# A change to a kernel

A Trainium2 kernel in raw Bass. Each change is traced through the code before it is run; then its result is given, and at the end why.

## The inputs

From the reference program:

~~~python
D_MODEL = 1024
BATCH = 1
SEQ = 256
DEPTH = 1
D_MIX = D_MODEL
HEAD_DIM = 64
SB_HEADS = 8
SB_WIDTH = SB_HEADS * HEAD_DIM
SG_HEADS = 8
SG_WIDTH = SG_HEADS * HEAD_DIM
D_IN = 3 * SB_WIDTH + 2 * SG_WIDTH
CHUNK = 128
Q_BLOCK = 128
N_GROUPS = 4
EXPERTS_PER_GROUP = 8
TOP_K = 2
D_EXPERT = 512
EPS = 1e-6
DA_HEADS = 4
DA_DIM = 64
NSA_HEADS = 8
NSA_GROUPS = 2
NSA_DIM = 64
NSA_CMP_BLOCK = 32
NSA_SEL_BLOCK = 64
NSA_TOPN = 16
NSA_WINDOW = 512
NSA_CMP_HIDDEN = 256
MEM_LEN = 256
CA_HEADS = 4
CA_DIM = 128
PEER_HEADS = 8
PEER_NKEYS = 128
PEER_EXPERTS = PEER_NKEYS * PEER_NKEYS
PEER_DKEY = 256
PEER_TOPK = 16
PEER_CHUNK = 128
DA_QK = DA_HEADS * 2 * DA_DIM
DA_V = DA_HEADS * 2 * DA_DIM
NSA_Q = NSA_HEADS * NSA_DIM
NSA_KV = 6 * NSA_GROUPS * NSA_DIM
NSA_G = NSA_HEADS * 3
IN_SIZES = (DA_QK, DA_QK, DA_V, NSA_Q, NSA_KV, NSA_G, D_MODEL, D_MODEL)
IN_TOTAL = DA_QK * 2 + DA_V + NSA_Q + NSA_KV + NSA_G + 2 * D_MODEL
_drawn_inputs = setup_inputs
def setup_inputs(seed=0):
    out = dict(first_inputs(seed))
    for name, value in second_inputs(seed + 1).items():
        if name != "x":
            out[name + "_2"] = value
    return out
def setup_inputs(seed=0):
    import zlib
    import numpy as np
    out = dict(_drawn_inputs(seed))
    spreads = {}
    factors = {'sg_norm_g': 4.612,
     'b_spatial': 3.265,
     'sb_out_norm_g': 3.105,
     'sg_out_norm_g': 3.976,
     'ffn_norm_g': 2.678,
     'b_router_group': 4.22,
     'b_router_expert': 4.327,
     'norm_mix_2': 4.17,
     'diff_subln_2': 5.756,
     'nsa_cmp_pos_2': 3.514,
     'nsa_ck_w1_2': 2.689,
     'nsa_ck_w2_2': 2.679,
     'norm_cross_2': 8.0,
     'norm_mem_2': 8.0,
     'norm_ffn_2': 45.961,
     'norm_final_2': 8.027}
    for name, (base, spread) in spreads.items():
        noise = np.random.default_rng([zlib.crc32(name.encode()), seed]).standard_normal(out[name].shape)
        drawn = base * np.exp(spread * noise) if base else spread * noise
        out[name] = __import__('jax').numpy.asarray(drawn.astype(out[name].dtype))
    for name, factor in factors.items():
        out[name] = (out[name] * factor).astype(out[name].dtype)
    return out
~~~

## The kernel

This version passes the check below. Parts that the changes do not touch are left out, as marked.

~~~python
from contextlib import ExitStack
import concourse.bass as bass
from concourse import mybir
F32 = mybir.dt.float32
F32R = mybir.dt.float32r
U32 = mybir.dt.uint32
ALU = mybir.AluOpType
ACT = mybir.ActivationFunctionType
AX = mybir.AxisListType.X
EPS = 1e-6
SLOTS = 64
LOWS_BEFORE_SUB = 45
TURN, TAKE = 50, 52
D = 1024
NC_CONST = dict(ident=128, tri=128, neg=128, m01=128, negu=128, neg1=128, one=128, dist=384, cmpb=128, cmpv=16,
# ... lines 16 to 19 left out
class Steps:
    def __init__(self, sem, names):
        self.sem, self.names, self.count = sem, list(names), 0
        self.value = {n: i + 1 for i, n in enumerate(self.names)}
        assert len(self.value) == len(self.names)
    def up(self, name):
        assert self.names[self.count] == name, (self.names[self.count], name)
        self.count += 1
        return self.sem, 1
    def at(self, name):
        return self.sem, self.value[name]
    def end(self):
        return self.sem, len(self.names)
class Own:
    def __init__(self, sem):
        self.sem, self.count = sem, 0
    def up(self):
        self.count += 1
        return self.sem, 1
    def at(self):
        return self.sem, self.count
class Bump:
    def __init__(self, t, lo, hi):
        self.t, self.at, self.hi = t, lo, hi
# ... lines 44 to 46 left out
        assert self.at <= self.hi, (self.at, self.hi)
        return a.rearrange(s, **kw) if s else a
def split_steps(u):
    return [f"{u}.{k}" for k in range(4)]
def program(nc, x, const, small, rows, w_in, w_sp, w_out, w_r, w_gate, w_up, w_down, mem, w_in2, ck1, ck2,
            w_a, w_b, w_out2, w_cq, w_ckv, w_co, w_pq, subk, peer_u, peer_v, fin2, out):
    with ExitStack() as ctx:
        place = {}
        def sb(name, shape, dt=F32):
            t = ctx.enter_context(nc.sbuf_tensor(name, shape, dt))
            place[name] = nc.sbuf_base - 4 * shape[1]
            return t
        def rounded(name, over, at, n):
            return nc.alloc_sbuf_tensor_at(name, [128, n], F32R, offset=place[over] + 4 * at)
        def sem(name):
            return ctx.enter_context(nc.semaphore(name))
        AR = sb("AR", [128, 8 * 4096])
        Wk = sb("Wk", [128, 9216])
        Hs = sb("Hs", [128, 2 * D])
        XSs = sb("XSs", [128, 2 * D])
        NTs = sb("NTs", [128, 8 * 256])
        CO = sb("CO", [128, sum(NC_CONST.values())])
# ... lines 69 to 74 stand in the diff
        def parts(t, widths):
            at, d = 0, {}
            for k, n in widths.items():
                d[k] = t[:, at:at + n]
                at += n
            return d
        co, sm, rw = parts(CO, NC_CONST), parts(SM, NC_SMALL), parts(RW, NC_ROWS)
        ident = co["ident"]
        H = Hs[:, :].rearrange("p (t d) -> p t d", t=2)
        XS = XSs[:, :].rearrange("p (t d) -> p t d", t=2)
        XZ = AR[:, 7 * 4096:7 * 4096 + 2048].rearrange("p (t d) -> p t d", t=2)
        NT = NTs[:, :].rearrange("p (c t) -> p c t", c=8)
        WR = Wk[:, 8900:9188].rearrange("p (c n) -> p c n", c=8)
        HI = [rounded(f"HI{i}", "AR", (4 + i) * 4096, 4096) for i in range(2)]
        LO = [rounded(f"LO{i}", "AR", i * 4096, 4096) for i in range(4)]
        XHt, XLt = rounded("XH", "XSs", 0, 2048), rounded("XL", "NTs", 0, 2048)
        X2 = tuple(v[:, :].rearrange("p (c t) -> p c t", c=8) for v in (XHt, XLt))
        def P(b, n=1):
            return PSt[:, b * 512:(b + n) * 512]
        def bc(ap, shape):
            return ap.broadcast_to(shape)
        def rows8(w):
# ... lines 97 to 100 left out
        ring = [sem(f"ring{i}") for i in range(7)]
# ... lines 102 to 104 left out
        for n, (name, src) in enumerate((("in0", w_in[0]), ("in1", w_in[1]), ("in2", w_in[2]), ("in4", w_in[4]),
# ... lines 106 to 111 left out
        for n, (name, src, half) in enumerate((
# ... lines 113 to 121 left out
        def raw(name):
            s = loads[name][1]
            return AR[:, s * 4096:s * 4096 + 4096] if s < 6 else Wk[:, 4800:8896]
        def load_piece(sp, name, behind=2):
# ... lines 126 to 128 left out
            src, dst = loads[name][0], raw(name)
            to = dst.rearrange("p (a n) -> p a n", a=src.shape[1]) if len(src.shape) == 3 else dst
# ... lines 131 to 137 left out
        def low_quarters(eng, name, highs, steps, quarters=range(4)):
            w, hi, lo = raw(name), HI[loads[name][2]][:, :], LO[loads[name][1]][:, :]
            for k in quarters:
                cs = slice(1024 * k, 1024 * k + 1024)
                eng.wait_ge(*highs.at(f"{name}.{k}"))
                eng.tensor_tensor(lo[:, cs], w[:, cs], hi[:, cs].bitcast(F32), ALU.subtract).then_inc(*steps.up(f"{name}.{k}"))
        def mm(pe, o, l, r, start, stop):
            return pe.matmul(o, l, r, start=start, stop=stop, skip_group_check=True)
# ... lines 146 to 186 left out
        def turn_act(act, X, gain, steps, tag, turned, name):
            for c in range(8):
                if c % 2 == 0:
                    act.wait_ge(*turned.at(f"{name}.{c // 2}"))
                act.activation(X[0][:, c, :], chunk(c), ACT.Copy, scale=1.0 if gain is None else gain[:, c:c + 1]).then_inc(
                    *steps.up(f"{tag}{c}"))
        def turn_dve(dve, X, gain, highs, steps, tag):
            for c in range(8):
                if c % 2 == 0:
                    dve.wait_ge(*highs.at(f"{tag}{c + 1}"))
                dve.scalar_tensor_tensor(X[1][:, c, :], chunk(c), 1.0 if gain is None else gain[:, c:c + 1],
                                         X[0][:, c, :].bitcast(F32), ALU.mult, ALU.subtract).then_inc(*steps.up(f"{tag}{c}"))
        def mean(dve, ss, width):
            return dve.tensor_scalar(ss, ss, 1.0 / width, EPS, ALU.mult, ALU.add)
        def square_sum(act, src, junk, ss):
            return act.activation(junk, src, ACT.Square, accum_out=ss)
        def square_sum_dve(dve, src, junk, ss):
            return dve.tensor_tensor_reduce(junk, src, src, 1.0, 0.0, ALU.mult, ALU.add, ss)
        def scaled(dve, o, i, s):
            return dve.tensor_scalar(o, i, s, None, ALU.mult)
        own, a_own = Own(sem("dve_own")), Own(sem("act_own"))
# ... lines 208 to 210 left out
        ld_x, ld_id, ld_sm, ld_co, ld_rw, ld_wr, ld_ws = (sem(f"ld_{n}") for n in ("x", "id", "sm", "co", "rw", "wr", "ws"))
        a_pe = Steps(sem("a_pe"), [*split_steps("turn"), *fours("q"), *fours("k"), "z0", "z1", "z2", *twos("v"), *twos("g"), *twos("u"),
                                   "sum0", "sum1", "sum2", "space", "pv", *split_steps("turn2"), "r00", "r01", "r10", "r11"])
        a_act = Steps(sem("a_act"), ["sq", "root", "xs0", "in0.0", "in0.1", "in0.2", *eights("x"), "in0.3", *split_steps("in1"), *fours("q"),
# ... lines 215 to 217 left out
        a_dve = Steps(sem("a_dve"), ["ss", "mean", "rstd", "xs1", "in0.0", "in0.1", *eights("x"), "in0.2", "in0.3", *split_steps("in1"),
# ... lines 219 to 222 left out
        a_pool = Steps(sem("a_pool"), ["ws"])
        wk = Bump(Wk, 0, 9200)
        w2 = Bump(AR, 6 * 4096, 8 * 4096)
        aq, ak = (wk(1024, "p (m t) -> p m t", m=4) for _ in range(2))
# ... lines 227 to 234 left out
        def mixers_sp(sp):
            sp.dma_start(H, x.rearrange("(t p) d -> p t d", p=128)).then_inc(ld_x, 16)
            sp.dma_start(CO[:, 0:128], const[:, 0:128]).then_inc(ld_id, 16)
            sp.dma_start(SM[:, :], small).then_inc(ld_sm, 16)
            load_piece(sp, "in0")
            sp.dma_start(CO[:, 128:], const[:, 128:]).then_inc(ld_co, 16)
            sp.dma_start(RW[:, 0:1536], rows).then_inc(ld_rw, 16)
# ... lines 242 to 252 left out
        def mixers_pe(pe):
# ... lines 254 to 266 left out
            for b, (kt, qt) in enumerate(blocks):
# ... lines 268 to 376 left out
        def mixers_dve(dve):
# ... lines 378 to 393 left out
            for b, (kt, qt) in enumerate(blocks):
# ... lines 395 to 398 left out
                if kt == qt:
                    v = s.rearrange("p (h t) -> p h t", h=8)
                    dve.wait_ge(*a_dve.at(f"sp{b}"))
                    dve.tensor_tensor(v, v, bc(co["m01"].unsqueeze(1), [128, 8, 128]), ALU.mult).then_inc(*a_dve.up(f"sp{b}m"))
# ... lines 403 to 410 left out
            for tt in range(2):
                t = dve.scalar_tensor_tensor(VG[:, tt, :], VG[:, tt, :], ST[:, 4 + tt:5 + tt], rw["sg"], ALU.mult, ALU.mult)
            t.then_inc(*a_dve.up("vg"))
            for b in (0, 2):
                v, zv = (t.rearrange("p (h t) -> p h t", h=8) for t in (T1[:, b * 1024:(b + 1) * 1024], P(2 * b, 2)))
                dve.wait_ge(*a_pe.at(f"sum{b}"))
                dve.tensor_tensor(v, zv, bc(co["neg"].unsqueeze(1), [128, 8, 128]), ALU.min).then_inc(*a_dve.up(f"min{b}"))
            dve.wait_ge(*a_pe.at("space"))
            dve.wait_ge(*a_act.at("u1"))
            for c in range(2):
                o = P(6, 2).rearrange("p (h c d) -> p h c d", h=8, c=2)[:, :, c, :]
                v, u = (t[:, c, a:].rearrange("p (h d) -> p h d", h=8) for t, a in ((MX, 512), (U1, 0)))
                dve.tensor_tensor(v, o, bc(sm["bsp"].unsqueeze(2), [128, 8, 64]), ALU.add).then_inc(*a_dve.up(f"mx{c}"))
                dve.wait_ge(*a_dve.at(f"mx{c}"))
                dve.tensor_tensor(v, v, u, ALU.mult).then_inc(*a_dve.up(f"mx{c}u"))
# ... lines 426 to 441 left out
        def mixers_pool(pool):
            pool.wait_ge(ld_ws, 16)
            pool.wait_ge(ld_co, 16)
            pool.tensor_tensor(WS, WS, bc(co["tri"].unsqueeze(1), [128, 8, 128]), ALU.mult).then_inc(*a_pool.up("ws"))
# ... lines 446 to 463 left out
        m_pe, m_act, m_dve = Steps(sem("m_pe"), m_pe_names), Steps(sem("m_act"), m_act_names), Steps(sem("m_dve"), m_dve_names)
        m_pool = Steps(sem("m_pool"), ["xl"])
        f_pe, f_act, f_dve = sem("f_pe"), sem("f_act"), sem("f_dve")
        f_ld = [sem(f"f_ld{i}") for i in range(3)]
        wk = Bump(Wk, 0, 4800)
        w2 = Bump(AR, 6 * 4096, 8 * 4096)
        XGH = rounded("XGH", "AR", 6 * 4096 + 6144, 2048)
# ... lines 471 to 486 left out
        PG = rounded("PG", "Wk", wk.at, 1024)[:, :].rearrange("p (b t n) -> p b t n", b=2, t=2)
        wk(1024)
        HP = wk(512, "p (b n) -> p b n", b=2)
        PT2 = rounded("PT2", "Wk", wk.at, 512)[:, :].rearrange("p (b n) -> p b n", b=2)
        wk(512)
        YH = rounded("YH", "Wk", wk.at, 1024)[:, :].rearrange("p (b n) -> p b n", b=2)
# ... lines 493 to 496 left out
        YL = rounded("YL", "AR", w2.at, 1024)[:, :].rearrange("p (b n) -> p b n", b=2)
        io = co["iota"]
        def experts_sp(sp):
            sp.wait_ge(*a_pe.at("r11"))
            for ex in range(32):
                for k, name in enumerate((f"eg{ex}", f"eu{ex}", f"ed{ex}")):
# ... lines 503 to 632 left out
        def route_dve(dve):
            steps = {
# ... lines 635 to 640 left out
                "ghot": lambda tt: dve.tensor_scalar(OG[:, tt, :], io[:, 0:4], XF[:, 0, tt, 0:1], None, ALU.is_equal),
                "gneg": lambda tt: scaled(dve, sc[:, 0, tt:tt + 1], M8[:, 0, tt, 0:1], -1.0),
                "gone": lambda tt: dve.reciprocal(sc[:, 2, tt:tt + 1], sc[:, 1, tt:tt + 1]),
                "masked": lambda tt: dve.tensor_tensor(EX[:, tt, :].rearrange("p (g n) -> p g n", g=4),
                                                       LG[:, tt, 4:36].rearrange("p (g n) -> p g n", g=4),
                                                       bc(OG[:, tt, :].unsqueeze(2), [128, 4, 8]), ALU.mult),
# ... lines 647 to 652 left out
                "share": lambda tt: dve.tensor_scalar(M8[:, 0, tt, 0:2], M8[:, 0, tt, 0:2], sc[:, 5, tt:tt + 1], sc[:, 2, tt:tt + 1],
                                                      ALU.mult, ALU.mult),
                "hot0": lambda tt: dve.tensor_scalar(OE[:, 0, tt, :], io[:, 0:8], XF[:, 1, tt, 0:1], None, ALU.is_equal),
                "hot1": lambda tt: dve.tensor_scalar(OE[:, 1, tt, :], io[:, 0:8], XF[:, 1, tt, 1:2], None, ALU.is_equal),
                "hots": lambda tt: dve.tensor_tensor(EX[:, tt, 0:8], OE[:, 0, tt, :], OE[:, 1, tt, :], ALU.add),
                "chosen": lambda tt: dve.tensor_tensor(SL[:, tt, :].rearrange("p (g n) -> p g n", g=4),
                                                       bc(EX[:, tt, 0:8].unsqueeze(1), [128, 4, 8]),
                                                       bc(OG[:, tt, :].unsqueeze(2), [128, 4, 8]), ALU.mult),
# ... lines 661 to 663 left out
                "gates": lambda tt: dve.tensor_tensor(CB[:, tt, :].rearrange("p (g n) -> p g n", g=4),
                                                      bc(EX[:, tt, 0:8].unsqueeze(1), [128, 4, 8]),
                                                      bc(OG[:, tt, :].unsqueeze(2), [128, 4, 8]), ALU.mult),
            }
            order = [*first, *second, *third]
            for k, name in enumerate(order):
# ... lines 670 to 679 left out
        def places_dve(dve, g):
            b = g % 2
            slot = bc(io[:, 0:64].unsqueeze(1), [128, 4, 64])
            for tt in range(2):
                pg = PG[:, b, tt, :].rearrange("p (e s) -> p e s", e=4)
                dve.tensor_tensor(pg, slot, bc(RK[:, tt, 4 * g:4 * g + 4].unsqueeze(2), [128, 4, 64]), ALU.is_equal).then_inc(
# ... lines 686 to 692 left out
        def experts_dve(dve):
# ... lines 694 to 711 left out
            dve.scalar_tensor_tensor(rkf, slf, -1000.0, P(0)[:, 0:64], ALU.mult, ALU.add).then_inc(*m_dve.up("rank0"))
# ... lines 713 to 720 left out
            dve.tensor_tensor(crf, crf, cbf, ALU.mult).then_inc(*m_dve.up("rest1"))
# ... lines 722 to 724 left out
            for ex in range(32):
# ... lines 726 to 733 left out
                dve.tensor_tensor(HM[:, b, :], SG[:, b, :], P(4 + b)[:, 256:512], ALU.mult).then_inc(*m_dve.up(f"h{ex}"))
# ... lines 735 to 741 left out
                dve.scalar_tensor_tensor(YL[:, b, :], P(6), SLOT_GATE[:, b:b + 1], YH[:, b, :].bitcast(F32), ALU.mult,
                                         ALU.subtract).then_inc(*m_dve.up(f"ys{ex}"))
# ... lines 744 to 748 left out
        def experts_pool(pool):
            pool.wait_ge(*m_act.at("xh"))
            pool.wait_ge(*m_pe.at("turn3"))
            pool.tensor_tensor(XHt[:, :], XSs[:, :], XGH[:, :].bitcast(F32), ALU.subtract).then_inc(*m_pool.up("xl"))
# ... lines 753 to 756 left out
        rest_places = [AR[:, 2 * 4096:3 * 4096], AR[:, 3 * 4096:4 * 4096], Wk[:, 4800:8896]]
# ... lines 758 to 761 left out
        def rest_sp(sp):
            with overflowed(sp):
                sp.wait_ge(*m_pe.at("add31"))
                for ex in range(32):
                    for k, (src, c) in enumerate(((w_gate[ex], 8), (w_up[ex], 8), (w_down[ex], 4))):
# ... lines 767 to 807 left out
        def rest_dve(dve):
            with overflowed(dve):
                for ex in range(32):
                    for tt in range(2):
                        dve.wait_ge(f_act, 4 * ex + tt + 1)
                        dve.wait_ge(f_pe, 10 * ex + 2 * tt + 2)
                        dve.scalar_tensor_tensor(RHM[:, tt, :], RSG[:, tt, :], CR[:, tt, ex:ex + 1], P(5 + 2 * tt), ALU.mult,
                                                 ALU.mult).then_inc(f_dve, 1)
# ... lines 816 to 827 left out
        def first_end_dve(dve):
# ... lines 829 to 836 left out
            for tt in range(2):
                t = dve.scalar_tensor_tensor(H[:, tt, :], H[:, tt, :], ST[:, tt:tt + 1], rw["fin1"], ALU.mult, ALU.mult)
# ... lines 839 to 853 left out
        for n in range(27):
# ... lines 855 to 858 left out
            if m is not None:
# ... lines 860 to 864 left out
            if m is not None:
                b_pe_names.append(f"turn{m}")
                b_act_names.append(f"pt{m}")
            for half in range(2):
                if half:
                    m = weighted(n - 3)
                    if m is not None:
# ... lines 872 to 888 left out
        b_dve_names += [*branch(0, ("sa", "sb", "sx")), *split_steps("kv0"), *eights("m"), *branch(1, ("sa", "sb", "sx")),
                        *split_steps("o20")]
        b_pe, b_act, b_dve = Steps(sem("b_pe"), b_pe_names), Steps(sem("b_act"), b_act_names), Steps(sem("b_dve"), b_dve_names)
        b_pool = Steps(sem("b_pool"), ["kp"])
        ld_c2 = sem("ld_c2")
        wk = Bump(Wk, 0, 9200)
        w2 = Bump(AR, 6 * 4096, 8 * 4096)
        bq, bk, qB, kV = (wk(1024, "p (m t) -> p m t", m=4) for _ in range(4))
# ... lines 897 to 904 left out
        OA = w2(1024, "p (t n) -> p t n", t=2)
# ... lines 906 to 922 left out
        MM = RW[:, :].rearrange("p (t d) -> p t d", t=2)
        MX2 = tuple(rounded(n, "AR", at, 2048)[:, :].rearrange("p (c t) -> p c t", c=8)
                    for n, at in (("MH", 6 * 4096), ("ML", 6 * 4096 + 2048)))
        junk = AR[:, 6 * 4096:6 * 4096 + 2048].rearrange("p (t d) -> p t d", t=2)
        ld_mem = sem("ld_mem")
# ... lines 928 to 946 left out
        def mixers2_pe(pe):
# ... lines 948 to 967 left out
            def piece_pe(i):
# ... lines 969 to 995 left out
                elif i == 7:
                    pe.wait_ge(*b_act.at("vc"))
                    vcb = bc(VC.rearrange("p (g d) -> p g d", g=2).unsqueeze(2), [8, 2, 4, 64])
# ... lines 999 to 1032 left out
            for n in range(27):
                if n < 24:
                    r, lq, rk, m, mk, _ = score_of(n)
# ... lines 1036 to 1040 left out
                if m is not None:
# ... lines 1042 to 1050 left out
                elif n == 15:
                    pe.wait_ge(*b_dve.at("oa"))
                    for c in range(4):
                        for tt in range(2):
                            t = tr(pe, P(4 + c // 2)[:, (c % 2) * 256 + tt * 128:(c % 2) * 256 + tt * 128 + 128],
                                   OA[:, tt, c * 128:c * 128 + 128])
                    t.then_inc(*b_pe.up("oturn"))
                m = weighted(n - 3)
                if m is not None:
# ... lines 1060 to 1088 left out
        def mixers2_act(act):
# ... lines 1090 to 1099 left out
            def evac(dst, tag, bank, scale=1.0):
                for m in range(4):
                    act.wait_ge(*b_pe.at(f"{tag}{m}"))
                    act.activation(dst[:, m, :], P(bank + m % 2)[:, 0:256], ACT.Copy, scale=scale).then_inc(*b_act.up(f"{tag}{m}"))
# ... lines 1104 to 1136 left out
            for n in range(27):
# ... lines 1138 to 1146 left out
                if m is not None:
# ... lines 1148 to 1154 left out
                elif n in (11, 12):
# ... lines 1156 to 1158 left out
                    for h in range(4):
                        t = square_sum(act, P(4 + tt)[:, h * 128:h * 128 + 128], OA[:, tt, h * 128:h * 128 + 128],
# ... lines 1161 to 1186 left out
        def mixers2_dve(dve):
# ... lines 1188 to 1199 left out
            for i in range(2):
                t = dve.tensor_tensor_reduce(S4[:, i, 0:64], lam[:, 128 * i:128 * i + 64], lam[:, 128 * i + 64:128 * i + 128], 1.0, 0.0,
                                             ALU.mult, ALU.add, lm[:, i:i + 1])
                t.then_inc(*b_dve.up(f"lam{i}"))
            dve.wait_ge(*b_act.at("lam"))
            dve.tensor_scalar(lm[:, 4:5], lm[:, 3:4], lm[:, 2:3], -0.2, ALU.subtract, ALU.add).then_inc(*own.up())
# ... lines 1206 to 1208 left out
            def piece_dve(i):
                if i == 0:
                    dve.wait_ge(*b_act.at("kv3"))
                    dve.tensor_tensor(KP[:, 0:16, :], kV[:, 0:2, :].rearrange("p g (c l) -> p (g c) l", l=32),
                                      bc(sm["pos"].unsqueeze(1), [128, 16, 32]), ALU.add).then_inc(*b_dve.up("tk"))
# ... lines 1214 to 1216 left out
                elif i == 8:
                    dve.wait_ge(*b_pe.at("spread"))
                    dve.tensor_tensor(BDV, P(6)[0:64, :], co["bd"][0:64, :], ALU.mult).then_inc(*b_dve.up("bd"))
                elif i == 10:
# ... lines 1221 to 1229 left out
                    dve.tensor_tensor(scf, scf, bc(csf[0].unsqueeze(2), [128, 16, 8]), ALU.subtract).then_inc(*b_dve.up("csub"))
                elif i == 12:
# ... lines 1232 to 1237 left out
                    dve.tensor_tensor(csf[3], csf[2], GT.rearrange("p t (h j) -> p (t h) j", j=3)[:, :, 0], ALU.mult).then_inc(
                        *b_dve.up("cgate"))
                elif i == 13:
                    for tt in range(2):
                        dve.tensor_tensor(SC[:, tt, :, :], SC[:, tt, :, :],
                                          bc(co["cmpv"][:, tt * 8:tt * 8 + 8].unsqueeze(1), [128, 8, 8]), ALU.mult).then_inc(
                            *b_dve.up(f"cval{tt}"))
                    dve.wait_ge(*b_dve.at("cval1"))
                    dve.tensor_tensor(scf, scf, bc(csf[3].unsqueeze(2), [128, 16, 8]), ALU.mult).then_inc(*b_dve.up("cw"))
            def weights(n):
                if n < 8:
# ... lines 1249 to 1257 left out
                    for tt, cs in tiles:
                        t = dve.scalar_tensor_tensor(S4[:, n % 4, cs], S4[:, n % 4, cs], den[:, n, tt:tt + 1], S4[:, (n + 1) % 4, cs],
                                                     ALU.mult, ALU.add)
                    t.then_inc(*b_dve.up(f"w{n}"))
                else:
# ... lines 1263 to 1267 left out
                    dve.tensor_tensor(den[:, n, :], den[:, n, :], GT[:, :, h * 3 + 1 + j], ALU.mult).then_inc(*b_dve.up(f"den{n}"))
# ... lines 1269 to 1272 left out
            for n in range(27):
# ... lines 1274 to 1276 left out
                if m is not None:
                    weights(m)
                if n < 24:
# ... lines 1280 to 1287 left out
                    dve.scalar_tensor_tensor(s, co["dist"], slope, P(n % 2)[:, 0:384], ALU.mult, ALU.add).then_inc(*b_dve.up(f"dist{n}"))
# ... lines 1289 to 1299 left out
                elif n == 14:
                    dve.wait_ge(*b_dve.at("orstd"))
                    for tt in range(2):
                        v, o = (t.rearrange("p (h d) -> p h d", h=4) for t in (OA[:, tt, :], P(4 + tt)))
                        t = dve.tensor_tensor(v, o, bc(ST[:, 16 + 4 * tt:20 + 4 * tt].unsqueeze(2), [128, 4, 128]), ALU.mult)
                    t.then_inc(*b_dve.up("oa"))
                elif n == 16:
                    dve.wait_ge(*b_pe.at("oturn"))
                    for c in range(4):
                        t = dve.tensor_scalar(OAT[:, c, :], P(4 + c // 2)[:, (c % 2) * 256:(c % 2) * 256 + 256], sm["g_sub"], 0.8,
                                              ALU.mult, ALU.mult)
# ... lines 1311 to 1326 left out
            def branches(tt):
                for j in range(2):
                    cs = slice(j * 512, j * 512 + 512)
                    dve.wait_ge(*b_pe.at(f"a{tt}{j}"))
                    dve.tensor_tensor(SGA[:, tt, cs], SGA[:, tt, cs], P(4 + j), ALU.mult).then_inc(*b_dve.up(f"sa{tt}{j}"))
                    dve.wait_ge(*b_pe.at(f"b{tt}{j}"))
                    dve.tensor_tensor(SGB[:, tt, cs], SGB[:, tt, cs], P(6 + j), ALU.mult).then_inc(*b_dve.up(f"sb{tt}{j}"))
                    dve.wait_ge(*b_dve.at(f"sb{tt}{j}"))
# ... lines 1335 to 1343 left out
        c_pe = Steps(sem("c_pe"), [*fours("k"), *split_steps("turnx"), "r00", "r01", "r10", "r11", *twos("v"), *split_steps("turnz"), *fours("q"), "score",
                                   *fours("turnp"), "o0", "o1", "w00", "w01", "w10", "w11"])
        c_act = Steps(sem("c_act"), [*fours("k"), *eights("x"), *split_steps("o21"), *split_steps("kv1"), "sqz", "rootz",
                                     *split_steps("cq"), *twos("v"), *eights("z"), *fours("q"), "soft", *fours("pt"),
                                     "o0", "o1", *split_steps("pq0"), *split_steps("pq1")])
        c_dve = Steps(sem("c_dve"), [*eights("x"), *split_steps("o21"), "r00", "r01", *split_steps("kv1"),
# ... lines 1350 to 1352 left out
        wk = Bump(Wk, 0, 9200)
        cqT, ckT = (wk(1024, "p (m t) -> p m t", m=4) for _ in range(2))
# ... lines 1355 to 1497 left out
                hc = 4 * ui + m
                p_pe_names.append(f"q{hc}")
                p_act_names.append(f"q{hc}")
                if m:
                    p_pe_names.append(f"key{hc - 1}")
                    p_act_names.append(f"key{hc - 1}")
            p_pe_names.append(f"key{hc}")
            p_act_names.append(f"key{hc}")
        p_pe = Steps(sem("p_pe"), [*p_pe_names, "t0", "t1", "t2"])
        p_act = Steps(sem("p_act"), [*p_act_names, "exp", "t0", "t1", "t2"])
        p_dve = Steps(sem("p_dve"), ["ss", "mean", "rstd", "xs1", *eights("x"), "ga0", "gc0", "ga1", "gc1", "ga2", "gc2", "sub", "gates"])
        p_pool = Steps(sem("p_pool"), [*split_steps("pq2"), *split_steps("pq3"), "gb0", "gl0", "gm0", "gb1", "gl1", "gm1", "gb2", "gl2", "gm2"])
        ld_sk = sem("ld_sk")
        RAW = Wk[:, 0:5120].rearrange("p (b n) -> p b n", b=5)
        TLt, THt = rounded("TL", "Wk", 0, 5120), rounded("TH", "Wk", 5120, 3072)
        TL, TH = TLt[:, :].rearrange("p (b n) -> p b n", b=5), THt[:, :].rearrange("p (b n) -> p b n", b=3)
        tile_in = [sem(f"tile_in{i}") for i in range(5)]
        t_high, t_low, did = sem("t_high"), sem("t_low"), sem("did")
        SKS = [Wk[:, at:at + 1024].rearrange("p (a n) -> p a n", a=8) for at in (5120, 7168)]
        QP = RW[:, 0:1024].rearrange("p (a t) -> p a t", a=4)
        b0 = Bump(CO, 128, 2000)
# ... lines 1519 to 1525 stand in the diff
        BS = b1(256, "p (a k) -> p a k", a=16)
        BJ = b1(256, "p (a k) -> p a k", a=16).bitcast(U32)
        BF = b1(512, "p (c a k) -> p c a k", c=2, a=16)
        DF = b1(256, "p (a k) -> p a k", a=16)
        BG = b1(256, "p (a k) -> p a k", a=16)
        II = b1(512, "p (c t n) -> p c t n", c=2, t=2)
        gs = b1(32, "p (k a) -> p k a", k=2)
        S = w2(4096, "p (a n) -> p a n", a=32)
        CA = w2(50 * 16, "p (a n) -> p a n", a=16)
        GA, GB, GC = (w2(1024, "p (t n j) -> p t n j", t=2, j=16) for _ in range(3))
        XH, XL = X2
        by_tt = lambda v: v.rearrange("p (t h) k -> p t h k", t=2)
        tsv, tfv = (v.rearrange("p (t h c) k -> p t h c k", t=2, c=2) for v in (TS, TF))
        spans = ((0, 1), (1, 2), (2, 3), (3, 4), (4, 5), (5, 8), (8, 16))
        def rows_of(v, tt, ui):
            return v[:, tt * 8 + 2 * ui:tt * 8 + 2 * ui + 2, :]
        def four(v):
            return v.rearrange("p (h k) j -> p h k j", h=2)
        def peer_sp(sp):
            for name, step in (("pq2", c_pe.at("q3")), ("pq3", c_pe.at("w11"))):
                sp.wait_ge(*step)
                load_piece(sp, name)
        def peer_pe(pe):
            pe.wait_ge(*p_act.at("xs0"))
            pe.wait_ge(*p_dve.at("xs1"))
            turn_pe(pe, XZ, p_pe, "turn")
            def keys(hc):
                m, b = hc % 4, 4 + hc % 4
                pe.wait_ge(*p_act.at(f"q{hc}"))
                if hc >= 4:
                    pe.wait_ge(*p_act.at(f"key{hc - 4}"))
# ... lines 1557 to 1559 left out
            for ui in range(4):
                lows = c_dve if ui < 2 else p_pool
                for m in range(4):
                    hc = 4 * ui + m
                    if hc >= 4:
                        pe.wait_ge(*p_act.at(f"q{hc - 4}"))
# ... lines 1566 to 1569 left out
                    if m:
                        keys(hc - 1)
                keys(hc)
        def pairs_turned_pe(pe):
            pe.wait_ge(*p_dve.at("gates"))
            bg = BG.rearrange("p (t h) k -> p t (h k)", t=2)
            for n, src in enumerate((II[:, 0], II[:, 1], bg)):
# ... lines 1577 to 1579 left out
        def peer_act(act):
# ... lines 1581 to 1583 left out
            square_sum(act, H[:, 0, :], XS[:, 0, :], ST[:, 0:1]).then_inc(*p_act.up("sq"))
            act.wait_ge(*p_dve.at("mean"))
            act.activation(ST[:, 0:2], ST[:, 0:2], ACT.Sqrt).then_inc(*p_act.up("root"))
            act.wait_ge(*p_dve.at("rstd"))
            act.activation(XZ[:, 0, :], H[:, 0, :], ACT.Copy, scale=ST[:, 0:1]).then_inc(*p_act.up("xs0"))
            turn_act(act, X2, sm["g_peer"], p_act, "x", p_pe, "turn")
            def keys(hc):
                v = S.rearrange("p (t a) n -> p t a n", t=2)[:, :, hc, :]
                act.wait_ge(*p_pe.at(f"key{hc}"))
                act.activation(v, P(4 + hc % 4)[:, 0:256].rearrange("p (t n) -> p t n", t=2), ACT.Copy).then_inc(*p_act.up(f"key{hc}"))
            for ui in range(4):
                if 1 <= ui < 3:
                    high_quarters(act, f"pq{ui + 1}", p_act)
                for m in range(4):
                    hc = 4 * ui + m
                    act.wait_ge(*p_pe.at(f"q{hc}"))
                    if hc >= 4:
                        act.wait_ge(*p_pe.at(f"key{hc - 4}"))
                    act.activation(QP[:, m, :], P(hc % 4)[:, 0:256], ACT.Copy).then_inc(*p_act.up(f"q{hc}"))
                    if m:
                        keys(hc - 1)
                keys(hc)
                if ui == 2:
                    high(act, 0)
                    high(act, 1)
        def high(act, i):
            act.wait_ge(tile_in[i % 5], 16 * (i // 5 + 1))
            if i >= 3:
                act.wait_ge(did, i - 2)
            act.activation(TH[:, i % 3], RAW[:, i % 5], ACT.Copy).then_inc(t_high, 1)
        def gates_exp_act(act):
# ... lines 1615 to 1621 stand in the diff
        def low(dve):
            i = lows_made.count
            dve.wait_ge(t_high, i + 1)
            dve.tensor_tensor(TL[:, i % 5], RAW[:, i % 5], TH[:, i % 3].bitcast(F32), ALU.subtract).then_inc(*lows_made.up())
        def top16(dve, src, vals, idx, rws, between):
            for k in (0, 8):
                for a in rws:
                    t = dve.max(vals[:, a, k:k + 8], src[:, a, :])
                t.then_inc(*own.up())
                between(dve)
                dve.wait_ge(*own.at())
                for a in rws:
                    t = dve.max_index(idx[:, a, k:k + 8], vals[:, a, k:k + 8], src[:, a, :])
                t.then_inc(*own.up())
                dve.wait_ge(*own.at())
                if k == 0:
                    for a in rws:
                        t = dve.match_replace(src[:, a, :], vals[:, a, 0:8], src[:, a, :], -3e38)
                    t.then_inc(*own.up())
                    between(dve)
                    dve.wait_ge(*own.at())
        def rows_reached(dve, ui):
# ... lines 1644 to 1646 left out
            for tt in range(2):
                p = rows_of(BF[:, 0], tt, ui).rearrange("p h k -> p (h k)")
                t = dve.tensor_tensor(GA[:, tt], bc(p.unsqueeze(2), [128, 32, 16]), bc(co["pst"].unsqueeze(1), [128, 32, 16]), ALU.is_ge)
            return t
        def row_keys(eng, ui):
            for tt in range(2):
                t = eng.tensor_tensor(four(GB[:, tt]), four(GA[:, tt]), bc(rows_of(DF, tt, ui).unsqueeze(2), [128, 2, 16, 16]), ALU.mult)
            return t
        def row_starts(eng):
            for tt in range(2):
                t = eng.tensor_tensor(GA[:, tt], GA[:, tt], bc(co["plen"].unsqueeze(1), [128, 32, 16]), ALU.mult)
# ... lines 1658 to 1660 left out
        def columns_hit(dve, ui, between):
# ... lines 1662 to 1668 left out
            dve.tensor_tensor(bq, pq, bq, ALU.subtract).then_inc(*own.up())
            dve.wait_ge(*own.at())
            for tt in range(2):
                t = dve.tensor_tensor(GC[:, tt], bc(bq[:, tt].unsqueeze(2), [128, 32, 16]),
                                      bc(co["iota"][:, 0:16].unsqueeze(1), [128, 32, 16]), ALU.is_equal)
            return t
        def column_keys(eng, ui):
            hs = slice(2 * ui, 2 * ui + 2)
            for tt in range(2):
                t = eng.tensor_tensor(four(GC[:, tt]), four(GC[:, tt]), bc(tfv[:, tt, hs, 1, :].unsqueeze(2), [128, 2, 16, 16]), ALU.mult)
# ... lines 1679 to 1681 left out
        def peer_dve(dve):
            dve.wait_ge(*c_dve.at("w11"))
            square_sum_dve(dve, H[:, 1, :], XS[:, 1, :], ST[:, 1:2]).then_inc(*p_dve.up("ss"))
            dve.wait_ge(*p_act.at("sq"))
            dve.wait_ge(*p_dve.at("ss"))
            mean(dve, ST[:, 0:2], D).then_inc(*p_dve.up("mean"))
            dve.wait_ge(*p_act.at("root"))
# ... lines 1689 to 1691 left out
            turn_dve(dve, X2, sm["g_peer"], p_act, p_dve, "x")
            for ui in range(4):
                between = low if ui >= 2 else nothing
                for half in range(2):
                    dve.wait_ge(*p_act.at(f"key{4 * ui + (2 * half + 1 if ui else 3)}"))
                    top16(dve, S, TS, TIi, [tt * 16 + 4 * ui + m for tt in range(2) for m in (2 * half, 2 * half + 1)], between)
                    if ui == 1:
                        low(dve)
                        if half == 0:
                            low(dve)
# ... lines 1702 to 1704 left out
                for a0, a1 in spans:
                    nb = 16 // (a0 + 1)
                    shape = [128, 2, a1 - a0, nb]
                    for tt in range(2):
                        dve.tensor_tensor(cav[:, tt, :, at:at + (a1 - a0) * nb].rearrange("p h (a b) -> p h a b", b=nb),
                                          bc(tsv[:, tt, hs, 0, a0:a1].unsqueeze(3), shape),
                                          bc(tsv[:, tt, hs, 1, 0:nb].unsqueeze(2), shape), ALU.add)
# ... lines 1712 to 1720 left out
                dve.tensor_tensor(dfv[:, :, :, 1:16], tfv[:, :, hs, 0, 1:16], tfv[:, :, hs, 0, 0:15], ALU.subtract)
                dve.tensor_copy(dfv[:, :, :, 0:1], tfv[:, :, hs, 0, 0:1])
                if ui:
                    dve.wait_ge(*p_pool.at(f"gl{ui - 1}"))
                    columns_hit(dve, ui - 1, between).then_inc(*p_dve.up(f"gc{ui - 1}"))
                    low(dve)
                top16(dve, CA, BS, BJ, [tt * 8 + h for tt in range(2) for h in (2 * ui, 2 * ui + 1)], low if ui else nothing)
                if ui:
                    dve.wait_ge(*p_pool.at(f"gm{ui - 1}"))
                    second_keys(dve, ui - 1)
                    low(dve)
# ... lines 1732 to 1735 left out
            low(dve)
            dve.wait_ge(*own.at())
            row_keys(dve, 3).then_inc(*own.up())
            low(dve)
            row_starts(dve).then_inc(*own.up())
            low(dve)
            dve.wait_ge(*own.at())
            columns_hit(dve, 3, low).then_inc(*own.up())
            low(dve)
            dve.wait_ge(*own.at())
            column_keys(dve, 3).then_inc(*own.up())
            low(dve)
# ... lines 1748 to 1750 left out
            dve.tensor_tensor(BG, BS, bc(BS[:, :, 0:1], [128, 16, 16]), ALU.subtract).then_inc(*p_dve.up("sub"))
            for _ in range(3):
                low(dve)
            dve.wait_ge(*p_act.at("exp"))
            dve.tensor_reduce(gs[:, 0, :], BG, AX, ALU.add).then_inc(*own.up())
            dve.wait_ge(*own.at())
            dve.reciprocal(gs[:, 1, :], gs[:, 0, :]).then_inc(*own.up())
            dve.wait_ge(*own.at())
            dve.tensor_tensor(BG, BG, bc(gs[:, 1, :].unsqueeze(2), [128, 16, 16]), ALU.mult).then_inc(*p_dve.up("gates"))
        def peer_pool(pool):
            low_quarters(pool, "pq2", p_act, p_pool)
            low_quarters(pool, "pq3", p_act, p_pool)
            for ui in range(4):
                if ui:
                    pool.wait_ge(*p_dve.at(f"gc{ui - 1}"))
                    column_keys(pool, ui - 1).then_inc(*p_pool.up(f"gm{ui - 1}"))
                if ui < 3:
                    pool.wait_ge(*p_dve.at(f"ga{ui}"))
                    row_keys(pool, ui).then_inc(*p_pool.up(f"gb{ui}"))
                    pool.wait_ge(*p_pool.at(f"gb{ui}"))
                    row_starts(pool).then_inc(*p_pool.up(f"gl{ui}"))
# ... lines 1772 to 1785 stand in the diff
            for i in range(257):
                if i < 256:
                    if i >= 5:
                        sp.wait_ge(did, i - 4)
                    sp.dma_start(RAW[:, i % 5], peer_u[i] if i < 128 else peer_v[:, i - 128, :]).then_inc(tile_in[i % 5], 16)
                k = i - 5
                if 0 <= k < 128:
                    sp.wait_ge(gelu_done, k + 1)
                    sp.dma_start(g_hold[k], GE[k % 3]).then_inc(g_out[k % 3], 16)
                j = i - 126
                if 0 <= j < 128:
                    if j == 0:
                        sp.wait_ge(pairs, 64)
                    sp.wait_ge(g_out[j % 3], 16 * (j // 3 + 1))
                    if j >= 7:
                        sp.wait_ge(w_low, j - 6)
                    sp.dma_start(GL[j % 7], g_hold[j]).then_inc(g_in[j % 7], 16)
                if i == 140:
                    sp.dma_start(NTs[:, 0:1024], fin2).then_inc(ld_fin, 16)
            sp.wait_ge(*e_dve.at("out"))
            sp.dma_start(out.rearrange("(t p) d -> p t d", p=128), XS).then_inc(st_out, 16)
            sp.wait_ge(st_out, 16)
        def dense_pe(pe):
            def up(i):
                o = P(4 + i % 4)[:, 0:256]
                pe.wait_ge(t_low, i + 1)
                if i < 4:
                    pe.wait_ge(*p_act.at(f"key{12 + i}"))
                else:
                    pe.wait_ge(gelu_done, i - 3)
                for c in range(8):
                    cs = slice(c * 128, c * 128 + 128)
# ... lines 1818 to 1830 stand in the diff
                pe.wait_ge(t_low, i + 1)
                pe.wait_ge(w_low, j + 1)
                if j == 0:
                    pe.wait_ge(stored, 64)
                for tt in range(2):
                    ts = slice(tt * 128, tt * 128 + 128)
                    for n in range(2):
                        ns = slice(n * 512, n * 512 + 512)
                        t = three(pe, P(2 * tt + n), WH[:, b, ts], WL[:, b, ts], TH[:, i % 3, ns], TL[:, i % 5, ns], j == 0, j == 127)
                t.then_inc(did, 1)
            for i in range(128):
# ... lines 1842 to 1849 stand in the diff
            def gelu(i):
                act.wait_ge(did, i + 1)
                if i >= 3:
                    act.wait_ge(g_out[i % 3], 16 * (i // 3))
                act.activation(GE[i % 3], P(4 + i % 4)[:, 0:256], ACT.Gelu).then_inc(gelu_done, 1)
            def store(g):
                act.wait_ge(pairs, g + 1)
                act.activation(C[:, 4 * g:4 * g + 4, :], P(g % 4).rearrange("p (k n) -> p k n", k=4), ACT.Copy).then_inc(stored, 1)
            def weight_high(j):
                act.wait_ge(gated, j + 1)
                if j >= 2:
                    act.wait_ge(did, 127 + j)
                act.activation(WH[:, j % 2, :], GL[j % 7], ACT.Copy).then_inc(w_high, 1)
            for i in range(255):
                if i >= 127:
                    weight_high(i - 127)
                if i + 2 < 256:
                    high(act, i + 2)
                if i == LOWS_BEFORE_SUB:
                    gates_exp_act(act)
                if i < 128:
# ... lines 1871 to 1895 stand in the diff
            for i in range(lows_made.count, 257):
                if i >= 129:
# ... lines 1898 to 1905 stand in the diff
                    h = H[:, tt, j * 512:(j + 1) * 512]
                    t = dve.tensor_tensor(h, P(2 * tt + j), h, ALU.add)
            t.then_inc(*e_dve.up("h"))
            dve.wait_ge(*e_dve.at("h"))
            square_sum_dve(dve, H[:, 1, :], XS[:, 1, :], ST[:, 1:2]).then_inc(*e_dve.up("ss"))
            dve.wait_ge(*e_act.at("sq"))
            dve.wait_ge(*e_dve.at("ss"))
            mean(dve, ST[:, 0:2], D).then_inc(*e_dve.up("mean"))
            dve.wait_ge(*e_act.at("root"))
            dve.reciprocal(ST[:, 0:2], ST[:, 0:2]).then_inc(*e_dve.up("rstd"))
            dve.wait_ge(*e_dve.at("rstd"))
            dve.wait_ge(ld_fin, 16)
            for tt in range(2):
# ... lines 1919 to 1930 stand in the diff
                pool.tensor_tensor(GL[j % 7], GL[j % 7], C[:, :, j], ALU.mult).then_inc(gated, 1)
        with nc.Block() as block:
            @block.sync
            def _(sp):
                mixers_sp(sp)
                experts_sp(sp)
                rest_sp(sp)
                mixers2_sp(sp)
                cross_sp(sp)
                peer_sp(sp)
                dense_sp(sp)
            @block.tensor
            def _(pe):
                mixers_pe(pe)
                experts_pe(pe)
                rest_pe(pe)
                mixers2_pe(pe)
                cross_pe(pe)
                peer_pe(pe)
                dense_pe(pe)
            @block.scalar
            def _(act):
# ... lines 1953 to 1961 left out
            def _(dve):
# ... lines 1963 to 1971 left out
            def _(pool):
# ... lines 1973 to 1977 left out
def constants():
# ... lines 1979 to 1988 left out
    d["neg1"] = -np.ones((128, 128))
    d["one"] = np.ones((128, 128))
# ... lines 1991 to 2012 left out
def layout(i):
# ... lines 2014 to 2030 left out
    qa, ka, va, qb, kv, gb, ga, gbb = np.split(w2, np.cumsum([512, 512, 512, 512, 768, 24, 1024]), axis=1)
# ... lines 2032 to 2068 left out
~~~

## The check

Each version is built for the chip and then run in the instruction-level simulator with its race detector on. The run must end, and the outputs must be finite and agree with the reference within bounds. A version can fail by a data race, a semaphore race, a deadlock, NaN or inf, wrong values, a read of memory that it has not written, or a refusal by the build. The simulator fills memory that was never written with NaN and refuses most reads of bytes that still belong to an earlier tile.

## Change 1, to the kernel above

~~~diff
--- before.py
+++ after.py
@@ -69,6 +69,7 @@
         SM = sb("SM", [128, sum(NC_SMALL.values())])
         RW = sb("RW", [128, 2048])
         ST = sb("ST", [128, 64])
+        GLT = sb("GLT", [128, 256], F32R)
         X8 = ctx.enter_context(nc.sbuf_tensor("X8", [128, 2, 2, 8], U32))
         FL = ctx.enter_context(nc.sbuf_tensor("FL", [128, 1], mybir.dt.int32))
         PSt = ctx.enter_context(nc.psum_tensor("PS", [128, 8 * 512], F32))
@@ -1519,7 +1520,9 @@
         b1 = Bump(AR, 0, 4096)
         wk = Bump(Wk, 8192, 9216)
         w2 = Bump(AR, 6 * 4096, 8 * 4096)
-        I1T, I2T, GTT = (wk(256) for _ in range(3))
+        I1T, I2T = (wk(256) for _ in range(2))
+        GHT = rounded("GHT", "Wk", wk.at, 256)
+        wk(256)
         TS = b0(512, "p (a k) -> p a k", a=32)
         TF = b0(512, "p (a k) -> p a k", a=32)
         TIi = b0(512, "p (a k) -> p a k", a=32).bitcast(U32)
@@ -1615,7 +1618,7 @@
             act.wait_ge(*p_dve.at("sub"))
             act.activation(BG, BG, ACT.Exp).then_inc(*p_act.up("exp"))
         def pairs_turned_act(act):
-            for n, dst in enumerate((I1T, I2T, GTT)):
+            for n, dst in enumerate((I1T, I2T, GHT[:, :])):
                 act.wait_ge(*p_pe.at(f"t{n}"))
                 act.activation(dst, P(n)[:, 0:256], ACT.Copy).then_inc(*p_act.up(f"t{n}"))
         lows_made = Own(t_low)
@@ -1772,14 +1775,20 @@
         g_hold = nc.dram_tensor("g_hold", (128, 128, 256), F32, kind="Internal").ap()
         GE = [RW[:, 1536:1792], RW[:, 1792:2048], wk(256)]
         GL = [CO[:, 128 + 256 * k:384 + 256 * k] for k in range(7)]
-        OA3, OB3 = ([v[:, at + 512 * k:at + 512 * k + 512].rearrange("p (k n) -> p k n", k=4) for k in range(3)]
-                    for v, at in ((RW, 0), (CO, 128)))
+        OA2, OBH, OBL = ([rounded(f"{n}{k}", v, at, 512)[:, :].rearrange("p (k n) -> p k n", k=4) for k, (v, at) in enumerate(homes)]
+                         for n, homes in (("OA", (("RW", 0), ("RW", 512))), ("OBH", (("CO", 128), ("CO", 640))),
+                                          ("OBL", (("RW", 1024), ("CO", 1152)))))
         WHt, WLt = rounded("WH", "RW", 0, 512), rounded("WL", "RW", 512, 512)
         WH, WL = (v[:, :].rearrange("p (b n) -> p b n", b=2) for v in (WHt, WLt))
         C = AR[:, :].rearrange("p (t n) -> p t n", t=256)
         g_out, g_in = [sem(f"g_out{i}") for i in range(3)], [sem(f"g_in{i}") for i in range(7)]
         ld_fin, st_out = sem("ld_fin"), sem("st_out")
-        pairs, marks_v, marks_p, stored = (sem(n) for n in ("pairs", "marks_v", "marks_p", "stored"))
+        marks, split, pairs, stored, gates_low, lows_gated = (
+            sem(n) for n in ("marks", "split", "pairs", "stored", "gates_low", "lows_gated"))
+        def group_at(i):
+            if 0 <= i < 74 and (i + 1) * 64 // 74 > i * 64 // 74:
+                return i * 64 // 74
+            return None
         gelu_done, gated, w_high, w_low = (sem(n) for n in ("gelu_done", "gated", "w_high", "w_low"))
         e_act, e_dve = Steps(sem("e_act"), ["sq", "root"]), Steps(sem("e_dve"), ["h", "ss", "mean", "rstd", "out"])
         def dense_sp(sp):
@@ -1818,13 +1827,14 @@
                     t = three(pe, o, TH[:, i % 3, cs], TL[:, i % 5, cs], XH[:, c, :], XL[:, c, :], c == 0, c == 7)
                 t.then_inc(did, 1)
             def take(g):
-                b = g % 3
-                pe.wait_ge(marks_v, g + 1)
-                pe.wait_ge(marks_p, g + 1)
+                b = g % 2
+                pe.wait_ge(split, g + 1)
                 if g >= 4:
                     pe.wait_ge(stored, g - 3)
                 for k in range(4):
-                    t = mm(pe, P(g % 4)[:, k * 128:k * 128 + 128], OA3[b][:, k, :], OB3[b][:, k, :], True, True)
+                    o = P(g % 4)[:, k * 128:k * 128 + 128]
+                    mm(pe, o, OA2[b][:, k, :], OBH[b][:, k, :], True, False)
+                    t = mm(pe, o, OA2[b][:, k, :], OBL[b][:, k, :], False, True)
                 t.then_inc(pairs, 1)
             def down(j):
                 b, i = j % 2, 128 + j
@@ -1842,8 +1852,9 @@
                 up(i)
                 if i == TURN:
                     pairs_turned_pe(pe)
-                if 0 <= i - TAKE < 64:
-                    take(i - TAKE)
+                g = group_at(i - TAKE - 2)
+                if g is not None:
+                    take(g)
             for j in range(128):
                 down(j)
         def dense_act(act):
@@ -1871,25 +1882,25 @@
                     gelu(i)
                 if i == TURN:
                     pairs_turned_act(act)
-                if 0 <= i - TAKE < 64:
-                    store(i - TAKE)
+                g = group_at(i - TAKE - 2)
+                if g is not None:
+                    store(g)
             act.wait_ge(*e_dve.at("h"))
             square_sum(act, H[:, 0, :], XS[:, 0, :], ST[:, 0:1]).then_inc(*e_act.up("sq"))
             act.wait_ge(*e_dve.at("mean"))
             act.activation(ST[:, 0:2], ST[:, 0:2], ACT.Sqrt).then_inc(*e_act.up("root"))
-        def mark(eng, o, tok):
-            return eng.tensor_scalar(o, io, I1T[:, tok:tok + 1], GTT[:, tok:tok + 1], ALU.is_equal, ALU.mult)
         def dense_dve(dve):
-            def marks(g):
+            def one_hot(o, keys, g):
+                return dve.tensor_tensor(o, bc(io.unsqueeze(1), [128, 4, 128]), bc(keys[:, 4 * g:4 * g + 4].unsqueeze(2), [128, 4, 128]),
+                                         ALU.is_equal)
+            def mark(g):
                 if g == 0:
                     dve.wait_ge(*p_act.at("t2"))
-                if g >= 3:
-                    dve.wait_ge(pairs, g - 2)
-                dve.tensor_tensor(OB3[g % 3], bc(io.unsqueeze(1), [128, 4, 128]),
-                                  bc(I2T[:, 4 * g:4 * g + 4].unsqueeze(2), [128, 4, 128]), ALU.is_equal)
-                for k in range(2):
-                    t = mark(dve, OA3[g % 3][:, k, :], 4 * g + k)
-                t.then_inc(marks_v, 1)
+                    dve.tensor_tensor(GLT[:, :], P(2)[:, 0:256], GHT[:, :].bitcast(F32), ALU.subtract).then_inc(gates_low, 1)
+                if g >= 2:
+                    dve.wait_ge(pairs, g - 1)
+                one_hot(OA2[g % 2], I1T, g)
+                one_hot(OBH[g % 2], I2T, g).then_inc(marks, 1)
             def weight_low(j):
                 dve.wait_ge(w_high, j + 1)
                 dve.tensor_tensor(WL[:, j % 2, :], GL[j % 7], WH[:, j % 2, :].bitcast(F32), ALU.subtract).then_inc(w_low, 1)
@@ -1898,8 +1909,9 @@
                     weight_low(i - 129)
                 if i < 256:
                     low(dve)
-                if 0 <= i - TAKE - 1 < 64:
-                    marks(i - TAKE - 1)
+                g = group_at(i - TAKE - 1)
+                if g is not None:
+                    mark(g)
             dve.wait_ge(did, 256)
             for tt in range(2):
                 for j in range(2):
@@ -1919,12 +1931,16 @@
                 t = dve.scalar_tensor_tensor(XS[:, tt, :], H[:, tt, :], ST[:, tt:tt + 1], NTs[:, 0:1024], ALU.mult, ALU.mult)
             t.then_inc(*e_dve.up("out"))
         def dense_pool(pool):
-            pool.wait_ge(*p_act.at("t2"))
+            pool.wait_ge(gates_low, 1)
             for g in range(64):
-                if g >= 3:
-                    pool.wait_ge(pairs, g - 2)
-                mark(pool, OA3[g % 3][:, 2, :], 4 * g + 2)
-                mark(pool, OA3[g % 3][:, 3, :], 4 * g + 3).then_inc(marks_p, 1)
+                ones = OBH[g % 2].bitcast(F32)
+                high, low = (bc(v[:, 4 * g:4 * g + 4].bitcast(F32).unsqueeze(2), [128, 4, 128]) for v in (GHT, GLT))
+                pool.wait_ge(marks, g + 1)
+                if g >= 2:
+                    pool.wait_ge(pairs, g - 1)
+                pool.tensor_tensor(OBL[g % 2], ones, low, ALU.mult).then_inc(lows_gated, 1)
+                pool.wait_ge(lows_gated, g + 1)
+                pool.tensor_tensor(OBH[g % 2], ones, high, ALU.mult).then_inc(split, 1)
             pool.wait_ge(stored, 64)
             for j in range(128):
                 pool.wait_ge(g_in[j % 7], 16 * (j // 7 + 1))
~~~

### Trace

1. The hunks in order.
   - `GLT` is added: [128,256] F32R in SBUF, 1024 bytes per partition.
   - `GTT` becomes `GHT`, a rounded tensor at Wk 8704..8960, with `wk(256)` still reserving it. I1T and I2T keep 8192..8704.
   - `pairs_turned_act` writes `GHT` in place of `GTT`.
   - `OA3`/`OB3` become two buffers each: `OA2` at RW 0 and 512, `OBH` at CO 128 and 640, `OBL` at RW 1024 and CO 1152.
   - `marks_v`, `marks_p` go. `marks`, `split`, `gates_low`, `lows_gated` and `group_at` come.
   - `take` waits on `split` and issues two matmuls per token.
   - PE and ACT call `take`/`store` by `group_at(i - TAKE - 2)`.
   - DVE calls `mark` by `group_at(i - TAKE - 1)`, builds both one-hots and makes `GLT`.
   - Pool multiplies the one-hots into `OBL` and then, in place, `OBH`.

2. Space. The sizes printed in full are AR 131072, Wk 36864, Hs 8192, XSs 8192, NTs 8192, RW 8192 and ST 256 bytes. CO and SM depend on widths in left-out lines, so the total cannot be formed. CO is at least 2000 words from `Bump(CO, 128, 2000)`. The named part is 200960 + 8000 = 208960, and 1024 more gives 209984 against about 208 KiB. About 3000 bytes stay for the rest of CO, SM, X8 and FL. Room is likely but not shown.

3. Overlay extents. `GHT` ends at 8960 and `GE`'s third `wk(256)` takes 8960..9216, the bound. `OBL[1]` ends at CO 1664, `OBL[0]` at RW 1536, where `GE[0]` starts. These are the same outer extents as the old three buffers. WH (RW 0..512) and WL (RW 512..1024) lie over `OA2`, to be ordered by `gated`.

4. Operand legality. DVE reads `P(2)` from PSUM and `GHT` from SBUF: one PSUM input, allowed. Pool touches only RW, CO, Wk and GLT, all SBUF. Matmul outputs are 128 columns in one bank. Both matmul operands are F32R, written by engines with an F32R output. Nothing here is refused.

5. Who writes `GHT` and `GLT` before reading? ACT's third pass signals `t2`. DVE does `dve.wait_ge(*p_act.at("t2"))`, then writes `GLT` with `then_inc(gates_low, 1)`. Pool starts with `pool.wait_ge(gates_low, 1)`. Bank 2 is read by DVE then. The first `take` to write bank 2 is g = 2, which needs `split` 3, hence `gates_low`. Ordered.

6. Buffer reuse. Group 0: DVE writes OA2[0], OBH[0], marks=1. Pool reads OBH[0], writes OBL[0], waits `lows_gated` 1, overwrites OBH[0], split=1. PE reads all three, pairs=1. Group 2: DVE waits pairs ≥ 1, which implies that chain ended. Pool waits marks ≥ 3 and pairs ≥ 1. `marks` hangs on the second one-hot only, but the VectorE queue is strict FIFO, as the Trainium skill's TensorE page says, and both ops are of the same size. The in-place multiply comes after the `lows_gated` wait, so the low product reads true ones.

7. Accumulation. Each token slice k of a bank opens with start True on the high product and closes with the low one directly after. By the Trainium skill's PSUM page, start clears the whole bank's bits, but the earlier slice k is already finished and its data stays. The second matmul adds onto columns whose bits the first just set. The values are right: one-hot times high plus one-hot times low.

8. The schedule of `group_at`. For n = 0: 1*64//74 = 0, not above 0, so None. n = 1: 128//74 = 1 > 0, group 0. A middle trip, n = 37: 38*64//74 = 32, 37*64//74 = 32, None. n = 38: 2496//74 = 33 > 32, group 32. n = 73: 74*64//74 = 64 > 4672//74 = 63, group 63. All 64 groups occur, the last at n = 73.

9. Does each loop reach n = 73? DVE: i = 53 + 73 = 126, inside its range to 257. Its start `lows_made.count` must be at most 54, and LOWS_BEFORE_SUB plus three lows suggests 48. PE: i = 54 + 73 = 127, the last trip of `range(128)`. ACT: i = 127, inside `range(255)`. So every call is emitted.

10. Do the early trips wait in a circle? DVE's `mark(g)` at i = 53+n waits for `take(g-2)`, issued at i ≤ 52+n on PE. That needs low number at most 52+n, which DVE issued earlier. The early pipeline moves.

11. What changed at the end of ACT's loop? Before, the last `store(63)` was at i = 52 + 63 = 115. Now it is at i = 127. The ACT loop body begins:
    `if i >= 127: weight_high(i - 127)`
    and `store` comes after it in the same trip. At i = 127 ACT therefore meets `weight_high(0)` first, with `act.wait_ge(gated, j + 1)`, that is gated ≥ 1.

12. Who increments `gated`? Only Pool's `pool.tensor_tensor(GL[j % 7], ...).then_inc(gated, 1)`, after `pool.wait_ge(stored, 64)`. Who increments `stored`? Only `store(g)` on ACT. When ACT stands at `weight_high(0)`, stores 0..62 have run: n = 72 gives 73*64//74 = 63 > 72*64//74 = 62, group 62 at i = 126. `stored` is 63. Pool waits for 64, and the 64th is behind ACT's own wait.

13. Can another path free it? PE reaches `take(63)` at i = 127: up(127) needs t_low 128 and gelu_done 124; `high(127)` was issued at ACT i = 125. The take needs split 64 and stored 60, both reachable, so pairs becomes 64. SP then passes `sp.wait_ge(pairs, 64)` and loads GL[0]. Pool still stands at stored ≥ 64. PE's `down(0)` needs w_low 1, which needs w_high 1 from ACT. DVE's `weight_low(0)` needs w_high as well. No engine can move `stored` or `gated`.

14. Weighing. The ring of ACT (gated ≥ 1) and Pool (stored ≥ 64) closes on every schedule, independent of timing. The buffer hand-offs before it are ordered, operands look legal, and the unseen space total is the one residue that could give a refusal first. The forecast is a hang in the dense phase at ACT trip 127.

Verdict before the run: it deadlocks (chance of passing: 3 in 100).

### Result

The version deadlocked.

~~~text
DeadlockException: Deadlock detected!
simulate(): machine quiescent with 17 timeline(s) still parked — deadlock:
  core 0 I-1155: parked on SemWait { wait: SyncWait { sync_type: semaphore, id: 166, ant_name: Some("pairs"), wait_mode: sem_ge_imm, wait_value: Some(64), wait_reg: None }, receive_overhead_ns: 0 }
  core 0 I-13154: parked on SemWait { wait: SyncWait { sync_type: semaphore, id: 150, ant_name: Some("t_low"), wait_mode: sem_ge_imm, wait_value: Some(128), wait_reg: None }, receive_overhead_ns: 12 }
  core 0 I-17016: parked on SemWait { wait: SyncWait { sync_type: semaphore, id: 146, ant_name: Some("tile_in2"), wait_mode: sem_ge_imm, wait_value: Some(416), wait_reg: None }, receive_overhead_ns: 4 }
  core 0 I-20213: parked on SemWait { wait: SyncWait { sync_type: semaphore, id: 149, ant_name: Some("t_high"), wait_mode: sem_ge_imm, wait_value: Some(128), wait_reg: None }, receive_overhead_ns: 7 }
[cut]
~~~

## Trying a fix

The printed part of the message, which is cut, shows a ring that closes before the one in step 12. SP waits at j = 0, in its trip 126, for `pairs` 64. Its load of tile 127 comes only in trip 127. The wait on `tile_in2` for 416 = 16 * (127 // 5 + 1) is ACT in `high(127)`, trip 125. DVE's `low(127)` waits for `t_high` 128, and PE's `up(127)` for `t_low` 128. Group 63 has n = 73, so `take(63)` stands behind `up(127)` at PE trip 54 + 73 = 127. The 74 in `group_at` set this off. A repair must put the last take at trip 126 or earlier and the last store before trip 127, where `weight_high(0)` comes first. Shortening the shared schedule cures both rings and keeps the three engines in step; moving only `store` would leave SP stuck.

~~~diff
--- before.py
+++ after.py
@@ -1787,6 +1787,6 @@
             sem(n) for n in ("marks", "split", "pairs", "stored", "gates_low", "lows_gated"))
         def group_at(i):
-            if 0 <= i < 74 and (i + 1) * 64 // 74 > i * 64 // 74:
-                return i * 64 // 74
+            if 0 <= i < 72 and (i + 1) * 64 // 72 > i * 64 // 72:
+                return i * 64 // 72
             return None
         gelu_done, gated, w_high, w_low = (sem(n) for n in ("gelu_done", "gated", "w_high", "w_low"))
~~~

With 72, n = 71 gives group 63, since 72 * 64 // 72 = 64 exceeds 63. The last mark falls in DVE trip 124, the last take and store in trip 125. Before `high(127)` ACT has stored 63 groups, and `take(63)` needs 60, so `pairs` reaches 64 without tile 127. SP then frees ACT, and store 64 precedes `weight_high(0)`. The first group stays at n = 1. The remaining risk is a fault in the later, not yet reached part, or in the values. Chance of passing: 90 in 100.

The patched version passed the check.

The pass confirms that the patched version ends with right values; it was not run on a chip. It cures the fault and gives up two of the 74 trips. The try's "A repair must put the last take at trip 126 or earlier" is false. Issuing the load of tile 127 ahead of SP's wait for `pairs`, with `store` placed before `weight_high`, is another place to mend, not tested.

## Why change 1 failed

Each engine's waits stand in its program order, so a wait for the full count may not stand ahead of a load that the last increment needs. This rule comes from the code. The kernel before the change kept it by issuing `take(63)` at i = 52 + 63 = 115, well before tile 127 was needed. The failing version's waits would hang a chip on every schedule (not run).

The trace in hindsight. The outcome was reached by a wrong cause: the run never reaches the trace's ring of `gated` and `stored`. Steps 8 and 9 found `take(63)` at i = 127 but left SP's loop out.

Step 12: "stores 0..62 have run" and "`stored` is 63"; ACT parks in trip 125, after `store(60)`, so 61. Step 13: "reachable, so pairs becomes 64" and "SP then passes"; `pairs` stays at 63 and SP is parked. Its "PE reaches `take(63)`" is false too: PE parks in `up(127)`, ahead of that call. Step 14: "at ACT trip 127"; the trip is 125.

The ring of step 12 stands in the code behind this one. The patched version lacks it, since `store(63)` falls at i = 125. Its pass also settles the space total of step 2. Step 9's `lows_made.count` rested on left-out lines.

To carry over. When a change spreads work over more trips of a pipelined loop, find the last trip on every engine and compare it with each wait for the full count, including one in the DMA-issuing loop that stands ahead of the load which that last trip needs.
